# A change to a kernel

A Trainium2 kernel in raw Bass. Each change is traced through the code before it is run; then its result is given, and at the end why.

## The inputs

From the reference program:

~~~python
D_MODEL = 1024
BATCH = 1
SEQ = 128
DEPTH = 2
DEC_BATCH = 1
DEC_SEQ = 256
PAST_LEN = 128
GRID_W = 64
HEAD_DIM = 64
NA_HEADS = 4
NA_WIDTH = NA_HEADS * HEAD_DIM
NA_WIN_ROWS = 8
NA_WIN_COLS = 16
NA_QBLK_COLS = 16
NA_KBLK_COLS = NA_QBLK_COLS + NA_WIN_COLS
SC_WIDTH = 256
DA_HEADS = 4
DA_DIM = 64
DA_QK_WIDTH = 2 * DA_HEADS * DA_DIM
DA_V_WIDTH = DA_HEADS * 2 * DA_DIM
MIX_WIDTH = NA_WIDTH + SC_WIDTH + DA_V_WIDTH
IN_WIDTH = 3 * NA_WIDTH + 3 * SC_WIDTH + 2 * DA_QK_WIDTH + DA_V_WIDTH
IN_SPLITS = (NA_WIDTH, 2 * NA_WIDTH, 3 * NA_WIDTH,
             3 * NA_WIDTH + SC_WIDTH, 3 * NA_WIDTH + 2 * SC_WIDTH, 3 * NA_WIDTH + 3 * SC_WIDTH,
             3 * NA_WIDTH + 3 * SC_WIDTH + DA_QK_WIDTH, 3 * NA_WIDTH + 3 * SC_WIDTH + 2 * DA_QK_WIDTH)
QBLK = 128
ROPE_BASE = 10000.0
N_EXPERTS = 16
N_EXPERT_GROUPS = 4
EXPERTS_PER_GROUP = N_EXPERTS // N_EXPERT_GROUPS
TOP_K = 2
D_EXPERT = 256
DEEPNORM_ALPHA = (2 * DEPTH) ** 0.25
LN_EPS = 1e-5
def setup_inputs(seed: int = 0) -> dict:
    key = jax.random.key(seed)
    def nrm(i, shape, std):
        return jax.random.normal(jax.random.fold_in(key, i), shape, jnp.float32) * std
    D = D_MODEL
    return {
        "x_prompt": nrm(0, (BATCH, SEQ, D), 1.0),
        "x_sample": nrm(1, (DEC_BATCH, DEC_SEQ, D), 1.0),
        "cache_na_k": nrm(2, (DEC_BATCH, DEPTH, PAST_LEN, NA_HEADS, HEAD_DIM), 1.0),
        "cache_na_v": nrm(3, (DEC_BATCH, DEPTH, PAST_LEN, NA_HEADS, HEAD_DIM), 1.0),
        "cache_da_k": nrm(4, (DEC_BATCH, DEPTH, PAST_LEN, 2 * DA_HEADS, DA_DIM), 1.0),
        "cache_da_v": nrm(5, (DEC_BATCH, DEPTH, PAST_LEN, DA_HEADS, 2 * DA_DIM), 1.0),
        "c": nrm(6, (DEC_BATCH, D), 1.0),
        "c_ctx": nrm(7, (D,), 1.0),
        "w_mod": nrm(8, (DEPTH, D, 6 * D), 0.5 * D ** -0.5),
        "b_mod": nrm(9, (DEPTH, 6 * D), 0.02),
        "w_in": nrm(10, (DEPTH, D, IN_WIDTH), D ** -0.5),
        "na_rel_bias": nrm(11, (DEPTH, NA_HEADS, 2 * NA_WIN_ROWS - 1, 2 * NA_WIN_COLS - 1), 0.1),
        "sc_conv_w": nrm(12, (DEPTH, 3, SC_WIDTH), 3 ** -0.5),
        "sc_conv_b": nrm(13, (DEPTH, SC_WIDTH), 0.02),
        "da_lambda": nrm(14, (DEPTH, 4, DA_DIM), 0.1),
        "da_norm_g": 1.0 + nrm(15, (DEPTH, 2 * DA_DIM), 0.02),
        "w_out": nrm(16, (DEPTH, MIX_WIDTH, D), DEEPNORM_BETA * MIX_WIDTH ** -0.5),
        "ln1_g": 1.0 + nrm(17, (DEPTH, D), 0.02),
        "ln1_b": nrm(18, (DEPTH, D), 0.02),
        "w_router": nrm(19, (D, N_EXPERTS), D ** -0.5),
        "b_router": nrm(20, (N_EXPERTS,), 0.01),
        "moe_w1": nrm(21, (DEPTH, N_EXPERTS, D, D_EXPERT), D ** -0.5),
        "moe_w3": nrm(22, (DEPTH, N_EXPERTS, D, D_EXPERT), D ** -0.5),
        "moe_w2": nrm(23, (DEPTH, N_EXPERTS, D_EXPERT, D), DEEPNORM_BETA * D_EXPERT ** -0.5),
        "ln2_g": 1.0 + nrm(24, (DEPTH, D), 0.02),
        "ln2_b": nrm(25, (DEPTH, D), 0.02),
    }
def setup_inputs(seed=0):
    import zlib
    import numpy as np
    out = dict(_drawn_inputs(seed))
    spreads = {}
    factors = {'cache_na_k': 7.546,
     'cache_na_v': 6.631,
     'na_rel_bias': 64.0,
     'sc_conv_b': 30.94,
     'da_lambda': 4.216,
     'da_norm_g': 28.77,
     'b_router': 2.704}
    for name, (base, spread) in spreads.items():
        noise = np.random.default_rng([zlib.crc32(name.encode()), seed]).standard_normal(out[name].shape)
        drawn = base * np.exp(spread * noise) if base else spread * noise
        out[name] = __import__('jax').numpy.asarray(drawn.astype(out[name].dtype))
    for name, factor in factors.items():
        out[name] = (out[name] * factor).astype(out[name].dtype)
    return out
~~~

## The kernel

This version passes the check below. Parts that the changes do not touch are left out, as marked.

~~~python
from contextlib import ExitStack
import numpy as np
import concourse.bass as bass
from concourse import mybir
ALU = mybir.AluOpType
ACT = mybir.ActivationFunctionType
AX = mybir.AxisListType
F32 = mybir.dt.float32
BF16 = mybir.dt.bfloat16
U32 = mybir.dt.uint32
P = 128
D = 1024
KC = D // P
DEPTH = 2
TILES = 3
T = TILES * P
LAT = 2 * P
GRID_W = 64
DA_HEADS = 4
NA_HEADS = 4
DH = 64
E = 16
# ... lines 23 to 30 left out
SCALE = DH ** -0.5
# ... lines 32 to 40 left out
COLS = BLOCKS + 1
# ... lines 42 to 45 left out
VALUES = 3
# ... lines 47 to 55 left out
SLOT_BANK = {"A": 0, "B": 2, "C": 4, "D": 6, "E": 7}
STEPS = [("da", h, t) for h in range(DA_HEADS) for t in range(TILES)] + \
        [("na", h, t) for h in range(NA_HEADS) for t in range(TILES)]
N_STEPS = len(STEPS)
MIX_DELAY = 4
# ... lines 61 to 69 stand in the diff
            order.append(("rope", n - 1))
    return order
def projected(n):
    return (n % VALUES, n // VALUES) if n < KEY0 else (VALUES + (n - KEY0) // 2, (n - KEY0) % 2)
# ... lines 74 to 79 stand in the diff
    jobs += [(("score", 0), "A"), (("score", 1), "B")]
    mixes = 0
    for i, (kind, h, t) in enumerate(STEPS):
        if i + 2 < N_STEPS:
            jobs.append((("score", i + 2), "ABC"[(i + 2) % 3]))
        jobs.append((("probT", i), "D"))
        if i > 0:
            last, g, u = STEPS[i - 1]
            if u == 0:
                jobs.append((("out", last, g), "E"))
            if last == "da" and u == 2:
                jobs.append((("mod", 2 + g), "D"))
        if mixes < DA_HEADS and i == 3 * mixes + 2 + MIX_DELAY:
            jobs.append((("mixT", mixes), "D"))
# ... lines 94 to 100 stand in the diff
    for name, slot in jobs:
        assert name not in plan, name
        plan[name] = (slot, turn[slot])
        turn[slot] += 1
    return plan, turn
def hybrid_step_kernel(nc, walls, experts_in, x_in, cond_in, cache_in, bias_in, conv_in, lam_in, lamc_in, gain_in,
                       ln_in, router_in, brouter_in, bmod_in, bmod1_in, const_in,
                       y_prompt, y_sample, new_na_k, new_na_v, new_da_k, new_da_v):
    plan, turns = psum_plan()
# ... lines 110 to 112 left out
    with ExitStack() as ctx:
        def sb(name, shape, dt=F32):
            return ctx.enter_context(nc.sbuf_tensor(name, shape, dt))
        def sem(name):
            return ctx.enter_context(nc.semaphore(name))
# ... lines 118 to 128 left out
        bias = attn[:, 0:1536].rearrange("p (h s c) -> p h s c", h=NA_HEADS, s=6)
        probs = attn[:, 1536:3840].rearrange("p (b m k) -> p b m k", b=3, m=2)
        probT = attn[:, 3840:4608].rearrange("p (b k t) -> p b k t", b=2, k=3)
        mod2_b = attn[:, 0:4096].rearrange("p (c v d) -> p c v d", c=2, v=2)
        gate_b = sb("gate_b", [P, 2, D])
        ln_b = sb("ln_b", [P, 2, D])
        wide = sb("wide", [P, 1280])
        mrow = sb("mrow", [P, 4, 256])
        bmod1 = sb("bmod1", [P, DEPTH, 2, KC])
        modT = sb("modT", [P, 2, 2, KC])
# ... lines 139 to 161 left out
        stats = sb("stats", [P, 6, 2, 6])
        mv = sb("mv", [P, 6, 2])
        lnv = sb("lnv", [P, 6, 3])
        half = sb("half", [P, 4])
# ... lines 166 to 177 left out
        psum = ctx.enter_context(nc.psum_tensor("psum", [P, 8, 512], F32))
# ... lines 179 to 183 left out
        xn = act_a
        h2 = shared[:, 0:3072].rearrange("p (t d) -> p t d", t=TILES)
        mix = tail[:, 0:TILES * D].rearrange("p (c t) -> p c t", c=8)
        hT = act_b.rearrange("p (k t) -> p k t", k=KC)
# ... lines 188 to 198 left out
        full = {s: sem(f"full_{s}") for s in SLOT_BANK}
        free = {s: sem(f"free_{s}") for s in SLOT_BANK}
        dve_done, act_done, pool_done = sem("dve_done"), sem("act_done"), sem("pool_done")
# ... lines 202 to 204 left out
        ln_in_s = sem("ln_in")
# ... lines 206 to 219 stand in the diff
        max_ready, prob_ready, av_done = sem("max_ready"), sem("prob_ready"), sem("av_done")
        ms_ready, rms_ready, on_ready, mix_sc = sem("ms_ready"), sem("rms_ready"), sem("on_ready"), sem("mix_sc")
        y_half = sem("y_half")
        h2_ready, h2_stored = sem("h2_ready"), sem("h2_stored")
# ... lines 224 to 238 left out
        def bank(name, n=1):
            b = SLOT_BANK[plan[name][0]]
            return psum[:, b:b + n, :] if n > 1 else psum[:, b, :]
        def claim(eng, L, name):
            slot, turn = plan[name]
            eng.wait_ge(free[slot], L * turns[slot] + turn + 1)
        def produced(ins, name):
            ins.then_inc(full[plan[name][0]], 1)
        def await_product(eng, L, name):
            slot, turn = plan[name]
            eng.wait_ge(full[slot], L * turns[slot] + turn + 1)
        def read_out(ins, name):
            ins.then_inc(free[plan[name][0]], 1)
        def await_read(eng, L, name):
            slot, turn = plan[name]
            eng.wait_ge(free[slot], L * turns[slot] + turn + 2)
        def before_last(L):
            return L.with_bounds(min_val=0, max_val=DEPTH - 2)
        def chain(eng, done):
            at = [0]
            def restart():
                at[0] = 0
                eng.sem_clear(done)
            def link(ins):
                at[0] += 1
                ins.then_inc(done, 1)
# ... lines 265 to 271 stand in the diff
        def stop_here(eng, name):
            eng.sem_inc(passed[name], 1)
        block = ctx.enter_context(nc.Block())
        @block.sync
        def _(sp):
# ... lines 277 to 280 left out
            sp.dma_start(bmod1[:, :, :, :], bmod1_in).then_inc(const_in_s, 16)
# ... lines 282 to 287 left out
            with sp.Fori(0, DEPTH) as L:
# ... lines 289 to 324 left out
                for m in range(1, PAIRS):
# ... lines 326 to 339 left out
                    with sp.Else():
                        if m > 1:
                            sp.wait_ge(pair_done, L * STAGES + (m + 1))
                        for q in buffers:
                            sp.sem_inc(up_in[q], 16)
                            sp.sem_inc(down_in[q], 16)
        @block.tensor
        def _(pe):
# ... lines 348 to 355 left out
            def mod_vector(L, v):
                claim(pe, L, ("mod", v))
                column_groups(bank(("mod", v))[:, 0:256], range(4), lambda g: item(L, MODS0 + 4 * (v - 2) + g))
                pe.drain().then_inc(full[plan[("mod", v)][0]], 1)
# ... lines 360 to 372 left out
            def first_mods_T(layer):
                pe.wait_ge(mod1_rows, layer + 1)
                for v in range(2):
                    for c in range(2):
                        ins = pe.transpose(ps_mod1T[:, v, c, :], mrow1[:, v, c * P:(c + 1) * P], ident)
                ins.then_inc(mod1T_full, 1)
# ... lines 379 to 381 left out
            def project(L, n, w):
# ... lines 383 to 386 left out
                if n < KEY0 and n % VALUES == 0:
                    await_read(pe, L, ("hT", part))
# ... lines 389 to 401 left out
            def rope(L, c):
                await_read(pe, L, ("proj", KEY0 + c))
                claim(pe, L, ("rope", c))
                src = kT[:, c, :] if c < 4 else qT[:, c - 4, :]
                ins = pe.matmul(bank(("rope", c))[:, 0:LAT], swap, src[:, P:P + LAT], start=True, stop=True)
                produced(ins, ("rope", c))
            def score(L, i):
                kind, h, t = STEPS[i]
# ... lines 410 to 432 left out
            def prob_transposes(L, i):
                kind, h, t = STEPS[i]
# ... lines 435 to 437 left out
            def attend(L, i):
                kind, h, t = STEPS[i]
# ... lines 440 to 458 left out
                if t == 2:
                    pe.drain().then_inc(full[plan[name][0]], 1)
            def out_proj(L, t):
# ... lines 462 to 478 left out
                if t == 2:
                    pe.drain().then_inc(full[plan[name][0]], 1)
                else:
                    produced(ins, name)
            def router_T(L, t):
                pe.wait_ge(h2_ready, 3 * L + t + 1)
                claim(pe, L, ("h2T", t))
                transposes(("h2T", t), KC, lambda k: h2[:, t, :].rearrange("p (a k) -> p a k", k=KC)[:, :, k])
            def router(L, t):
                await_read(pe, L, ("h2T", t))
# ... lines 489 to 560 left out
            for s in SLOT_BANK:
                pe.sem_inc(free[s], 1)
            for s in (pair_done, xT_full, up_full, hidT_full, down_full):
                pe.sem_inc(s, 1)
# ... lines 565 to 568 left out
            with pe.Fori(0, DEPTH) as L:
                w = {}
                for kind, n in projection_order():
                    if kind == "hT":
                        pe.wait_ge(pre_xn, 3 * L + n + 1)
                        claim(pe, L, (kind, n))
# ... lines 575 to 581 stand in the diff
                transposes("cacheT", 6, lambda c: cache[:, c * P:(c + 1) * P])
                for n in range(KEY0 + 9, KEY0 + 12):
                    await_read(pe, L, ("proj", n))
                claim(pe, L, "kout")
# ... lines 586 to 589 left out
                for i, (kind, h, t) in enumerate(STEPS):
# ... lines 591 to 597 left out
                    if mixes < DA_HEADS and i == 3 * mixes + 2 + MIX_DELAY:
                        pe.wait_ge(on_ready, 4 * L + mixes + 1)
                        claim(pe, L, ("mixT", mixes))
                        transposes(("mixT", mixes), 3, lambda k: on[:, k, :])
                        mixes += 1
                attend(L, N_STEPS - 1)
# ... lines 604 to 624 stand in the diff
                place = bank("place")
                for t in range(TILES):
                    for s in range(t + 1):
                        pe.matmul(place[:, t * E:(t + 1) * E], ones if s < t else utri, maskb[:, s * E:(s + 1) * E],
                                  start=(s == 0), stop=(s == t), skip_group_check=True)
                for t in range(TILES):
# ... lines 631 to 636 stand in the diff
                    ins = pe.matmul(bank("index")[:, 0:2 * COLS], sel[:, n, :],
                                    where[:, n, :, :].rearrange("p a b -> p (a b)"),
                                    start=(n == 0), stop=(n == 2 * TILES - 1))
                produced(ins, "index")
# ... lines 641 to 656 left out
        def _(act):
            restart, link = chain(act, act_done)
            copy = ACT.Copy
            def pre_normalise(layer, t):
# ... lines 661 to 680 stand in the diff
                piece, piece_half = PIECES[item]
                await_product(act, L, name)
                if piece in V_COL:
                    col = V_COL[piece] + 256 * piece_half
                    ins = act.activation(v_sb[:, part, col:col + 256], bank(name)[:, 0:256], copy)
                elif piece in KCH:
                    ins = act.activation(kT[:, KCH[piece] + 2 * piece_half + part, 0:T], bank(name)[:, 0:T], copy)
                else:
                    ins = act.activation(qT[:, QCH[piece] + 2 * piece_half + part, :], bank(name)[:, 0:T], copy,
                                         scale=SCALE if piece in ("daq", "naq") else 1.0)
# ... lines 691 to 693 left out
            act.activation(conds[:, 0, :, :], condv[:, :, :], ACT.Exp, scale=-1.0).then_inc(cond_exp, 1)
            for s in (xT_ready, up_exp, hidT_ready):
                act.sem_inc(s, 1)
            act.sem_inc(yo_ready, 2)
            act.sem_inc(yo_stored, 32)
# ... lines 699 to 712 stand in the diff
                act.activation(lams[:, 2:4], lams[:, 0:2], ACT.Exp).then_inc(lam_exp, 1)
                await_product(act, L, "cacheT")
                read_out(act.activation(kT[:, :, 384:512], bank("cacheT", 2).rearrange("p a b -> p (a b)")[:, 0:768]
                                        .rearrange("p (c t) -> p c t", c=6), copy), "cacheT")
                await_product(act, L, "kout")
# ... lines 718 to 723 left out
                def exps(i):
                    kind, h, t = STEPS[i]
                    nk = P if t == 0 else 384
                    act.wait_ge(max_ready, N_STEPS * L + i + 1)
                    if i >= 3:
                        await_product(act, L, ("probT", i - 3))
                    n = 2 if kind == "da" else 1
                    for m in range(n):
                        src = bank(("score", i), 2)[:, m, 0:nk]
# ... lines 733 to 735 left out
                def probT_out(i):
                    kind, h, t = STEPS[i]
                    n = 1 if t == 0 else 3
                    name = ("probT", i)
                    await_product(act, L, name)
# ... lines 741 to 744 left out
                def head_out(i):
                    kind, h, t = STEPS[i]
                    name = ("out", kind, h)
                    await_product(act, L, name)
# ... lines 749 to 760 left out
                def mod_store(h):
                    act.wait_ge(mrow_ready, 4 * L + h + 1)
                    for c in range(2):
                        act.dma_start(mod_d[c, h, :].rearrange("(g n) -> g n", g=4),
                                      mrow[c:c + 97:32, h, :]).then_inc(mod_stored, 16)
                exps(0)
                mixes = 0
                for i in range(N_STEPS):
# ... lines 769 to 775 left out
                    if mixes < DA_HEADS and i == 3 * mixes + 2 + MIX_DELAY:
                        name = ("mixT", mixes)
                        await_product(act, L, name)
# ... lines 779 to 781 left out
                def h2T_out(t):
                    name = ("h2T", t)
                    await_product(act, L, name)
                    read_out(act.activation(hT[:, :, t * P:(t + 1) * P],
                                            bank(name, 2).rearrange("p a (b q) -> p (a b) q", q=P), copy), name)
                    act.wait_ge(h2_ready, 3 * L + t + 1)
                    act.dma_start(h2_d[t * P:(t + 1) * P, :], h2[:, t, :]).then_inc(h2_stored, 16)
                def logit_exps(t):
# ... lines 790 to 806 stand in the diff
                h2T_out(2)
# ... lines 808 to 816 left out
                def up_exps(i):
                    act.wait_ge(up_full, i + 1)
                    act.wait_ge(hid_ready, i)
                    act.activation(silu, psD[:, 0:DE], ACT.Exp, scale=-1.0).then_inc(up_exp, 1)
# ... lines 821 to 824 left out
                def block_out(after, j):
# ... lines 826 to 829 left out
                    act.dma_start(moe_d[bass.ds(j * P, P), :], yo).then_inc(yo_stored, 16)
# ... lines 831 to 841 left out
                act.wait_ge(gates_ready, L + 1)
# ... lines 843 to 857 stand in the diff
            act.wait_ge(x_out, 48)
            act.wait_ge(state_out, 64 * DEPTH + 16)
        @block.vector
        def _(dve):
            restart, link = chain(dve, dve_done)
            tt, ts, stt = dve.tensor_tensor, dve.tensor_scalar, dve.scalar_tensor_tensor
            def norm_stats(L, n, src):
                for half_n in range(2):
                    ins = dve.bn_stats(stats[:, n % 3, half_n, :], src[:, 512 * half_n:512 * half_n + 512])
                    link(ins)
                dve.bn_aggr(mv[:, n % 3, :], stats[:, n % 3, :, :].rearrange("p a b -> p (a b)")).then_inc(stats_ready, 1)
            def pre_stats(t):
                for half_n in range(2):
                    ins = dve.bn_stats(stats[:, 3 + t, half_n, :], x[:, t, 512 * half_n:512 * half_n + 512])
                    link(ins)
                dve.bn_aggr(mv[:, 3 + t, :], stats[:, 3 + t, :, :].rearrange("p a b -> p (a b)")).then_inc(pre_mv, 1)
            def mod_out(L, v):
                name = ("mod", v)
# ... lines 876 to 882 stand in the diff
            link(dve.memset(tab[:, T_NONE:T_NONE + 1], 0.0))
            dve.sem_inc(hid_ready, 1)
            dve.sem_inc(gained, 1)
            dve.sem_inc(silu_step, 3)
            link(dve.memset(condT[:, :, :], 0.0))
            link(dve.memset(half[:, 0:3], -0.5))
            dve.memset(half[:, 3:4], EPS).then_inc(cond_ready, 1)
            dve.wait_ge(cond_in_s, 16)
            dve.wait_ge(cond_exp, 1)
            link(ts(conds[:, 1, :, :], conds[:, 0, :, :], 1.0, None, ALU.add))
            link(dve.reciprocal(conds[:, 0, :, :], conds[:, 1, :, :]))
            tt(condT[:, :, 0:2], condv[:, :, :].rearrange("p c k -> p k c"),
               conds[:, 0, :, :].rearrange("p c k -> p k c"), ALU.mult).then_inc(cond_ready, 1)
            dve.wait_ge(x_in_s[0], 16)
            pre_stats(0)
            def first_mods_rows(layer):
                dve.wait_ge(mod1_full, layer + 1)
                dve.tensor_copy(mrow1[:, :, :], ps_mod1).then_inc(mod1_rows, 1)
            def first_mods_out(layer, b):
                dve.wait_ge(mod1T_full, layer + 1)
                for c in range(2):
                    for v in range(2):
                        ins = tt(modT[:, c, v, :].rearrange("p (g h) -> p g h", h=2),
                                 ps_mod1T[:, v, :, c::32].rearrange("p h g -> p g h"),
                                 b[:, v, :].rearrange("p (g h) -> p g h", h=2), ALU.add)
                ins.then_inc(mod1_biased, 1)
                dve.wait_ge(mod1_biased, layer + 1)
                ts(modT[:, :, 1, :], modT[:, :, 1, :], 1.0, None, ALU.add).then_inc(mod1_ready, 1)
            first_mods_rows(0)
            dve.wait_ge(const_in_s, 32)
            first_mods_out(0, bmod1[:, 0, :, :])
            for t in (1, 2):
                dve.wait_ge(x_in_s[t], 16)
                pre_stats(t)
            dve.wait_ge(router_in_s, 48)
            dve.tensor_copy(constb[:, 0:P], wide[:, 0:P]).then_inc(constb_ready, 1)
            dve.memset(constb[:, P:2 * P], 1.0).then_inc(constb_ready, 1)
            dve.tensor_copy(constb[:, 2 * P:3 * P], wide[:, P:2 * P]).then_inc(constb_ready, 1)
# ... lines 921 to 937 stand in the diff
                    dve.tensor_reduce(lams[:, a:a + 1], wide[:, 64 * a:64 * a + 64], AX.X, ALU.add).then_inc(lam_dot, 1)
                dve.wait_ge(lam_dot, 2 * L + 2)
                for c in range(8):
                    name = ("rope", c)
                    await_product(dve, L, name)
                    src = (kT[:, c, :] if c < 4 else qT[:, c - 4, :])[:, P:P + LAT]
# ... lines 944 to 946 left out
                    tt(src, src, wide[:, 0:LAT], ALU.add).then_inc(roped, 1)
# ... lines 948 to 952 left out
                def row_max(i):
                    kind, h, t = STEPS[i]
                    nk = P if t == 0 else 384
                    name = ("score", i)
                    await_product(dve, L, name)
# ... lines 958 to 968 left out
                def probabilities(i):
                    kind, h, t = STEPS[i]
# ... lines 971 to 974 left out
                    if kind == "da":
# ... lines 976 to 978 left out
                        stt(p[:, 0, :], p[:, 0, :], r[:, 0:1], p[:, 1, :], ALU.mult, ALU.subtract).then_inc(prob_ready, 1)
                    else:
                        link(dve.reciprocal(r[:, 0:1], rsum[:, i % 3, 0:1]))
                        ts(p[:, 0, :], p[:, 0, :], r[:, 0:1], None, ALU.mult).then_inc(prob_ready, 1)
                def head_scale(h):
                    dve.wait_ge(rms_ready, 4 * L + h + 1)
                    if h:
                        await_product(dve, L, ("mixT", h - 1))
# ... lines 987 to 989 left out
                    dve.sem_inc(on_ready, 1)
                def conv(c):
# ... lines 992 to 998 left out
                    dve.sem_inc(mix_sc, 1)
# ... lines 1000 to 1011 left out
                def residual(t, tmp):
# ... lines 1013 to 1021 stand in the diff
                    await_product(dve, L, name)
                    ins = tt(wide[:, 0:D], bank(name, 2).rearrange("p a b -> p (a b)"), gate_b[:, min(t, 1), :], ALU.mult)
                    read_out(ins, name)
# ... lines 1025 to 1027 left out
                def last_residual(half_n):
# ... lines 1029 to 1031 left out
                    else:
                        await_product(dve, L, name)
# ... lines 1034 to 1037 left out
                    else:
                        read_out(ins, name)
                        await_read(dve, L, name)
                    link(stt(x[:, t, c], x[:, t, c], ALPHA, wide[:, c], ALU.mult, ALU.add))
                    link(dve.bn_stats(stats[:, (3 + 2 * t) % 3, half_n, :], x[:, t, c]))
                    if half_n == 1:
# ... lines 1044 to 1056 stand in the diff
                dve.wait_ge(mod2_in, 16 * (L + 1))
                modulate(0)
                first_residual(1)
                last_residual(0)
                first_gain(1)
# ... lines 1062 to 1071 stand in the diff
                    return rt[:, n, :].rearrange("p (g j) -> p g j", j=4)
                def ranks(val, n_out, a, b):
# ... lines 1074 to 1084 left out
                for t in range(TILES):
                    await_read(dve, L, ("logit", t))
# ... lines 1087 to 1091 left out
                link(ts(v16(4), v16(4), 2.0, None, ALU.is_lt))
                link(tt(v16(5), v16(4), v16(3), ALU.mult))
                link(dve.tensor_reduce(rt[:, 6, 0:TILES * GROUPS], v44(5), AX.X, ALU.add))
                ranks(rt[:, 6, 0:TILES * GROUPS], rt[:, 7, 0:TILES * GROUPS].rearrange("p (t g) -> p t g", g=4), 0, 1)
                link(ts(rt[:, 7, 0:TILES * GROUPS], rt[:, 7, 0:TILES * GROUPS], 1.0, None, ALU.is_lt))
# ... lines 1097 to 1102 stand in the diff
                link(tt(v16(9).rearrange("p (t e) -> p t e", t=TILES), v16(9).rearrange("p (t e) -> p t e", t=TILES),
                        st[:, 3:6].rearrange("p (t u) -> p t u", u=1).broadcast_to([P, TILES, E]), ALU.mult))
                await_product(dve, L, "place")
                tokens = rt[:, 2, 0:E]
                read_out(dve.tensor_copy(rt[:, :, :].rearrange("p n e -> p (n e)")[:, TILES * E:(2 * TILES + 1) * E],
# ... lines 1108 to 1130 left out
                dve.sem_inc(who_ready, 1)
# ... lines 1132 to 1172 left out
                dve.sem_inc(sel_ready, 1)
# ... lines 1174 to 1181 left out
                dve.sem_inc(table_ready, 1)
                await_product(dve, L, "index")
                src = bank("index")[:, 0:2 * COLS]
# ... lines 1185 to 1190 left out
                dve.sem_inc(gates_ready, 1)
                first = dve.value_load(tabu[0:1, T_FIRST:T_FIRST + 1], min_val=1, max_val=BLOCKS * DEPTH + 1)
                count = dve.value_load(tabu[0:1, T_COUNT:T_COUNT + 1], min_val=1, max_val=BLOCKS)
                with dve.Fori(0, count) as j:
                    i = j + first
                    dve.wait_ge(up_exp, i + 1)
                    ts(silu, silu, 1.0, None, ALU.add).then_inc(silu_step, 1)
# ... lines 1198 to 1204 left out
                def combine(t):
                    a, b = fetched[2 * t], fetched[2 * t + 1]
                    dve.wait_ge(first_gated, 3 * L + t + 1)
                    dve.wait_ge(pick_in[2 * t + 1], 16 * (L + 1))
                    link(stt(a, b, gates[:, 1, t:t + 1], a, ALU.mult, ALU.add))
                    link(tt(a, a, gate_b[:, min(t, 1), :], ALU.mult))
                    residual(t, a)
# ... lines 1212 to 1226 stand in the diff
            def rstd(L, n):
                pool.wait_ge(stats_ready, 9 * L + n - 2)
                reciprocal_root(n % 3, rstd_ready)
            def pre_rstd_of(layer, t):
                pool.wait_ge(pre_mv, 3 * layer + t + 1)
# ... lines 1232 to 1238 stand in the diff
                pool.dma_start(cache[:, :], cache_in[l]).then_inc(layer_in_s, 16)
                pool.dma_start(convp[:, :, :], conv_in[l]).then_inc(layer_in_s, 16)
                pool.dma_start(lamv[:, :, :], lam_in[l].partition_broadcast(P)).then_inc(layer_in_s, 16)
                pool.dma_start(lamc[:, :], lamc_in[l].partition_broadcast(P)).then_inc(layer_in_s, 16)
                pool.dma_start(gain[:, :], gain_in[l].partition_broadcast(P)).then_inc(layer_in_s, 16)
                for g in range(4):
                    pool.dma_start(mrow[32 * g:32 * g + 32, :, :], bmod_in[l, g].partition_broadcast(32)).then_inc(bmod_in_s, 16)
# ... lines 1246 to 1250 left out
            pool.dma_start(bias[:, :, :, :], bias_in[0]).then_inc(layer_bias_in, 16)
            pool.sem_inc(gcol_ready, 1)
            with pool.Fori(0, DEPTH) as L:
                restart()
                pool.wait_ge(gained, 6 * L + 1)
                stop_here(pool, "pool")
                pool.dma_start(ln_b[:, :, :], ln_in[L, 0:2].partition_broadcast(P)).then_inc(ln_in_s, 16)
# ... lines 1258 to 1261 left out
                with pool.If(L < 1):
                    pool.wait_ge(ln_in_s, 16)
                    pool.wait_ge(roped, 8)
                    for q in range(4):
                        pool.dma_start(moe_d.rearrange("(b p) d -> p b d", p=P)[:, BLOCKS // 4 * q:BLOCKS // 4 * (q + 1), :],
                                       ln_b[:, 0:1, :].broadcast_to([P, BLOCKS // 4, D])).then_inc(filled, 16)
                    pool.wait_ge(filled, 64)
                for h in range(DA_HEADS):
# ... lines 1270 to 1272 left out
                    pool.tensor_tensor(msr[:, 2, :], msr[:, 1, :], half[:, 0:3], ALU.pow).then_inc(rms_ready, 1)
# ... lines 1274 to 1278 left out
                pool.dma_start(mod2_b[:, :, :, :], mod_d[:, 1:3, :].partition_broadcast(P)).then_inc(mod2_in, 16)
                for n in range(3, 9):
                    rstd(L, n)
                pool.wait_ge(h2_ready, 3 * L + 3)
                stop_here(pool, "pool")
                pool.dma_start(ln_b[:, :, :], ln_in[L, 2:4].partition_broadcast(P)).then_inc(ln_in_s, 16)
                pool.dma_start(gate_b[:, :, :], mod_d[:, 3, :].partition_broadcast(P)).then_inc(gate2_in, 16)
                pool.wait_ge(h2_stored, 16 * 3 * (L + 1))
                await_read(pool, L, "index")
# ... lines 1288 to 1291 left out
                with pool.Fori(0, count + 1) as j:
                    i = j + first + L
                    pool.wait_ge(xT_full, i)
                    pool.tensor_copy(gcol[:, :], gidx[:, bass.ds(j, 1)]).then_inc(gcol_ready, 1)
                    pool.wait_ge(gcol_ready, i + 1)
                    stop_here(pool, "pool")
                    pool.indirect_dma_start(xg, None, h2_d[:, :],
                                            bass.IndirectOffsetOnAxis(gcol[:, 0:1], 0)).then_inc(xg_in, 16)
# ... lines 1300 to 1306 left out
                for t in range(TILES):
                    for a in range(2):
# ... lines 1309 to 1324 stand in the diff
                    pool.dma_start(bias[:, :, :, :], bias_in[before_last(L) + 1]).then_inc(layer_bias_in, 16)
# ... lines 1326 to 1370 left out
        for n, (piece, half) in enumerate(PIECES):
# ... lines 1372 to 1393 left out
    ins = {
        "weights": _weights(a(w_mod), a(w_in), a(w_out)),
        "experts": _experts(a(moe_w1), a(moe_w3), a(moe_w2)),
        "x": np.concatenate([a(x_prompt)[0], a(x_sample)[0]]).reshape(TILES, P, D),
        "cond": np.stack([a(c_ctx), a(c)[0]]).reshape(2, P, KC).transpose(1, 0, 2),
        "cache": cache,
# ... lines 1400 to 1411 left out
    ins = {k: np.ascontiguousarray(v) for k, v in ins.items()}
# ... lines 1413 to 1422 left out
~~~

## The check

Each version is built for the chip and then run in the instruction-level simulator with its race detector on. The run must end, and the outputs must be finite and agree with the reference within bounds. A version can fail by a data race, a semaphore race, a deadlock, NaN or inf, wrong values, a read of memory that it has not written, or a refusal by the build. The simulator fills memory that was never written with NaN and refuses most reads of bytes that still belong to an earlier tile.

## Change 1, to the kernel above

~~~diff
--- before.py
+++ after.py
@@ -61,9 +61,13 @@
 def projection_order():
     order = []
     for n in range(KEY0):
-        if n < TILES:
-            order.append(("hT", n))
+        if n == 0:
+            order.append(("hT", 0))
         order.append(("proj", n))
+        if n % VALUES == 0 and n // VALUES < TILES - 1:
+            order.append(("xn", n // VALUES + 1))
+        if n % VALUES == 1 and n // VALUES < TILES - 1:
+            order.append(("hT", n // VALUES + 1))
     for n in range(2 * (len(PIECES) - VALUES)):
         order.append(("proj", KEY0 + n))
         if 0 < n <= ROPES:
@@ -74,6 +78,8 @@
 def psum_plan():
     jobs, at = [], 0
     for name in projection_order():
+        if name[0] == "xn":
+            continue
         jobs.append((name, "DE"[name[1] % 2] if name[0] == "rope" else "BCA"[at % 3]))
         at += name[0] != "rope"
     jobs += [("cacheT", "C"), ("kout", "B")]
@@ -94,7 +100,7 @@
             mixes += 1
     jobs += [(("y", t), "ABC"[t]) for t in range(TILES)]
     for t in range(TILES):
-        jobs += [(("h2T", t), "ABC"[t]), (("logit", t), "DED"[t])]
+        jobs += [(("h2T", t), "ABC"[t]), (("logit", t), "E")]
     jobs.append(("place", "E"))
     jobs.append(("index", "D"))
     turn, plan = {s: 0 for s in SLOT_BANK}, {}
@@ -206,14 +212,13 @@
         cond_exp, cond_ready = sem("cond_exp"), sem("cond_ready")
         constb_ready = sem("constb_ready")
         lam_dot, lam_exp = sem("lam_dot"), sem("lam_exp")
-        stats_ready, rstd_ready, xn_ready = sem("stats_ready"), sem("rstd_ready"), sem("xn_ready")
+        stats_ready, rstd_ready = sem("stats_ready"), sem("rstd_ready")
         pre_mv, pre_rstd, pre_xn = sem("pre_mv"), sem("pre_rstd"), sem("pre_xn")
         gained = sem("gained")
         mrow_ready, mod_stored = sem("mrow_ready"), sem("mod_stored")
         mod1_full, mod1_rows, mod1T_full, mod1_biased, mod1_ready = (
             sem(n) for n in ("mod1_full", "mod1_rows", "mod1T_full", "mod1_biased", "mod1_ready"))
         gate1_in, mod2_in, gate2_in = sem("gate1_in"), sem("mod2_in"), sem("gate2_in")
-        hT_second = sem("hT_second")
         roped = sem("roped")
         kout_ready, state_out = sem("kout_ready"), sem("state_out")
         bias_ready = sem("bias_ready")
@@ -265,7 +270,7 @@
                 eng.wait_ge(done, at[0])
             return restart, link
         ps_mod1 = psum[:, 6, :].rearrange("p (v n) -> p v n", v=2)
-        ps_mod1T = psum[:, 7, :].rearrange("p (v c r) -> p v c r", v=2, c=2)
+        ps_mod1T = psum[:, 6, :].rearrange("p (v c r) -> p v c r", v=2, c=2)
         psA, psB, psC, psD = (psum[:, 0:2, :].rearrange("p a b -> p (a b)"), psum[:, 2, :],
                               psum[:, 4:6, :].rearrange("p a b -> p (a b)"), psum[:, 6, :])
         passed = {e: sem(f"passed_{e}") for e in ("sp", "pe", "act", "pool")}
@@ -575,7 +580,7 @@
                         transposes((kind, n), KC, lambda k: xn[:, n, :].rearrange("p (a k) -> p a k", k=KC)[:, :, k])
                     elif kind == "rope":
                         rope(L, n)
-                    else:
+                    elif kind == "proj":
                         project(L, n, w)
                 pe.wait_ge(layer_in_s, (L + 1) * 16 * 5)
                 claim(pe, L, "cacheT")
@@ -604,21 +609,17 @@
                 for t in range(TILES):
                     out_proj(L, t)
                 with pe.If(L < DEPTH - 1):
-                    claim(pe, L, ("logit", 0))
+                    claim(pe, L, "index")
                     first_mods(lambda j: item(L, NEXT0 + j), (range(4),))
                 router_T(L, 0)
                 router_T(L, 1)
-                with pe.If(L < DEPTH - 1):
-                    claim(pe, L, ("logit", 1))
-                    first_mods_T(L + 1)
                 pe.wait_ge(router_in_s, 48)
                 router(L, 0)
-                with pe.If(L < DEPTH - 1):
-                    pe.wait_ge(mod1_ready, L + 2)
-                    stop_here(pe, "pe")
                 router(L, 1)
                 router_T(L, 2)
                 router(L, 2)
+                with pe.If(L < DEPTH - 1):
+                    first_mods_T(L + 1)
                 pe.wait_ge(constb_ready, 3)
                 pe.wait_ge(mask_ready, L + 1)
                 claim(pe, L, "place")
@@ -631,6 +632,9 @@
                     ins = pe.matmul(place[:, TILES * E:TILES * E + E], ones, maskb[:, t * E:(t + 1) * E],
                                     start=(t == 0), stop=(t == TILES - 1), skip_group_check=True)
                 produced(ins, "place")
+                with pe.If(L < DEPTH - 1):
+                    pe.wait_ge(mod1_ready, L + 2)
+                    stop_here(pe, "pe")
                 pe.wait_ge(sel_ready, L + 1)
                 claim(pe, L, "index")
                 for n in range(2 * TILES):
@@ -661,20 +665,16 @@
                 act.wait_ge(pre_rstd, 3 * layer + t + 1)
                 act.activation(xn[:, t, :], x[:, t, :], ACT.Identity, scale=lnv[:, 3 + t, 1:2],
                                bias=lnv[:, 3 + t, 2:3]).then_inc(pre_xn, 1)
-            def normalise(L, n, src, dst):
-                act.wait_ge(rstd_ready, 9 * L + n - 2)
-                act.activation(dst, src, ACT.Identity, scale=lnv[:, n % 3, 1:2],
-                               bias=lnv[:, n % 3, 2:3]).then_inc(xn_ready, 1)
-            def modulated(t, first_k):
+            def modulated(t):
                 src, c = bank(("hT", t), 2).rearrange("p a b -> p (a b)"), min(t, 1)
-                for k in range(first_k, KC):
+                for k in range(KC):
                     ins = act.activation(hT[:, k, t * P:(t + 1) * P], src[:, k * P:(k + 1) * P],
                                          ACT.Identity, scale=modT[:, c, 1, k:k + 1], bias=modT[:, c, 0, k:k + 1])
                 return ins
             def modulate_first(layer):
                 act.wait_ge(mod1_ready, layer + 1)
                 await_product(act, layer, ("hT", 0))
-                read_out(modulated(0, 0), ("hT", 0))
+                read_out(modulated(0), ("hT", 0))
             def project_out(L, n):
                 name = ("proj", n)
                 item, part = projected(n)
@@ -699,14 +699,14 @@
             act.sem_inc(state_out, 16)
             pre_normalise(0, 0)
             modulate_first(0)
-            pre_normalise(0, 1)
-            pre_normalise(0, 2)
             with act.Fori(0, DEPTH) as L:
                 restart()
                 for kind, n in projection_order():
                     if kind == "hT" and n > 0:
                         await_product(act, L, (kind, n))
-                        modulated(n, KC // 2).then_inc(hT_second, 1)
+                        read_out(modulated(n), (kind, n))
+                    elif kind == "xn":
+                        pre_normalise(L, n)
                     elif kind == "proj":
                         project_out(L, n)
                 act.wait_ge(lam_dot, 2 * L + 2)
@@ -790,17 +790,7 @@
                     name = ("logit", t)
                     await_product(act, L, name)
                     read_out(act.activation(rt[:, 0, t * E:(t + 1) * E], bank(name)[:, 0:E], ACT.Exp, scale=-1.0), name)
-                def post_norm(t):
-                    normalise(L, 3 + 2 * t, x[:, t, :], x[:, t, :])
-                def pre_norm(t):
-                    normalise(L, 4 + 2 * t, x[:, t, :], h2[:, t, :])
-                post_norm(0)
-                pre_norm(0)
-                post_norm(1)
-                pre_norm(1)
-                post_norm(2)
                 h2T_out(0)
-                pre_norm(2)
                 h2T_out(1)
                 logit_exps(0)
                 logit_exps(1)
@@ -843,15 +833,9 @@
                 for t in range(TILES):
                     act.wait_ge(pick_in[2 * t], 16 * (L + 1))
                     act.activation(fetched[2 * t], fetched[2 * t], copy, scale=gates[:, 0, t:t + 1]).then_inc(first_gated, 1)
-                normalise(L, 9, x[:, 0, :], x[:, 0, :])
-                normalise(L, 10, x[:, 1, :], x[:, 1, :])
                 with act.If(L < DEPTH - 1):
                     pre_normalise(L + 1, 0)
                     modulate_first(L + 1)
-                normalise(L, 11, x[:, 2, :], x[:, 2, :])
-                with act.If(L < DEPTH - 1):
-                    for t in (1, 2):
-                        pre_normalise(L + 1, t)
             for t in range(TILES):
                 act.wait_ge(gained, 6 * (DEPTH - 1) + 3 + t + 2)
                 act.dma_start(y_prompt if t == 0 else y_sample[(t - 1) * P:t * P, :], x[:, t, :]).then_inc(x_out, 16)
@@ -876,7 +860,10 @@
                 if v == 2:
                     dve.wait_ge(bmod_in_s, 64 * (L + 1))
                 await_product(dve, L, name)
-                link(tt(mrow[:, v - 2, :], bank(name)[:, 0:256], mrow[:, v - 2, :], ALU.add))
+                if v == 4:
+                    link(stt(mrow[:, v - 2, :], bank(name)[:, 0:256], 1.0, mrow[:, v - 2, :], ALU.add, ALU.add))
+                else:
+                    link(tt(mrow[:, v - 2, :], bank(name)[:, 0:256], mrow[:, v - 2, :], ALU.add))
                 dve.sem_inc(free[plan[name][0]], 1)
                 dve.sem_inc(mrow_ready, 1)
             link(dve.memset(tab[:, :], 1.0))
@@ -921,17 +908,6 @@
             dve.wait_ge(constb_ready, 3)
             with dve.Fori(0, DEPTH) as L:
                 restart()
-                dve.wait_ge(mod1_ready, L + 1)
-                for t in (1, 2):
-                    name = ("hT", t)
-                    await_product(dve, L, name)
-                    c = min(t, 1)
-                    for k in range(KC // 2):
-                        ins = ts(hT[:, k, t * P:(t + 1) * P], bank(name, 2).rearrange("p a b -> p (a b)")[:, k * P:(k + 1) * P],
-                                 modT[:, c, 1, k:k + 1], modT[:, c, 0, k:k + 1], ALU.mult, ALU.add)
-                    link(ins)
-                    dve.wait_ge(hT_second, 2 * L + t)
-                    dve.sem_inc(free[plan[name][0]], 1)
                 dve.wait_ge(layer_in_s, (L + 1) * 16 * 5)
                 link(tt(wide[:, 0:128].rearrange("p (a b) -> p a b", a=2), lamv[:, 0:3:2, :], lamv[:, 1:4:2, :], ALU.mult))
                 for a in range(2):
@@ -1013,9 +989,14 @@
                     ins = stt(x[:, t, :], x[:, t, :], ALPHA, tmp, ALU.mult, ALU.add)
                     link(ins)
                 dve.wait_ge(gate1_in, 16 * (L + 1))
-                def gain_bias(t):
-                    link(tt(x[:, t, :], x[:, t, :], ln_b[:, 0, :], ALU.mult))
-                    link(tt(x[:, t, :], x[:, t, :], ln_b[:, 1, :], ALU.add))
+                def centred(t, n, to, by):
+                    link(stt(to, x[:, t, :], mv[:, n % 3, 0:1], by, ALU.subtract, ALU.mult))
+                def scaled(L, n, to, plus):
+                    dve.wait_ge(rstd_ready, 9 * L + n - 2)
+                    return stt(to, to, lnv[:, n % 3, 1:2], plus, ALU.mult, ALU.add)
+                def gain_bias(t, n):
+                    centred(t, n, x[:, t, :], ln_b[:, 0, :])
+                    link(scaled(L, n, x[:, t, :], ln_b[:, 1, :]))
                     dve.sem_inc(gained, 1)
                 def first_residual(t):
                     name = ("y", t)
@@ -1044,13 +1025,11 @@
                         dve.bn_aggr(mv[:, (3 + 2 * t) % 3, :], stats[:, (3 + 2 * t) % 3, :, :].rearrange("p a b -> p (a b)"))\
                             .then_inc(stats_ready, 1)
                 def first_gain(t):
-                    dve.wait_ge(xn_ready, 9 * L + 1 + 2 * t)
-                    gain_bias(t)
+                    gain_bias(t, 3 + 2 * t)
                     norm_stats(L, 4 + 2 * t, x[:, t, :])
                 def modulate(t):
-                    dve.wait_ge(xn_ready, 9 * L + 2 + 2 * t)
-                    link(stt(h2[:, t, :], mod2_b[:, min(t, 1), 1, :], 1.0, h2[:, t, :], ALU.add, ALU.mult))
-                    tt(h2[:, t, :], h2[:, t, :], mod2_b[:, min(t, 1), 0, :], ALU.add).then_inc(h2_ready, 1)
+                    centred(t, 4 + 2 * t, h2[:, t, :], mod2_b[:, min(t, 1), 1, :])
+                    scaled(L, 4 + 2 * t, h2[:, t, :], mod2_b[:, min(t, 1), 0, :]).then_inc(h2_ready, 1)
                 dve.wait_ge(ln_in_s, (2 * L + 1) * 16)
                 first_residual(0)
                 first_gain(0)
@@ -1062,10 +1041,9 @@
                 last_residual(1)
                 modulate(1)
                 first_gain(2)
+                modulate(2)
                 with dve.If(L < DEPTH - 1):
                     first_mods_rows(L + 1)
-                    first_mods_out(L + 1, bmod1[:, bass.ds(before_last(L) + 1, 1), :, :].rearrange("p u v k -> p (u v) k"))
-                modulate(2)
                 def v16(n):
                     return rt[:, n, :]
                 def v44(n):
@@ -1097,6 +1075,8 @@
                 link(tt(v44(8), v44(4), rt[:, 7, 0:TILES * GROUPS].rearrange("p (g u) -> p g u", u=1)
                         .broadcast_to([P, TILES * GROUPS, 4]), ALU.mult))
                 dve.tensor_copy(maskb[:, :], v16(8)).then_inc(mask_ready, 1)
+                with dve.If(L < DEPTH - 1):
+                    first_mods_out(L + 1, bmod1[:, bass.ds(before_last(L) + 1, 1), :, :].rearrange("p u v k -> p (u v) k"))
                 link(tt(v16(9), v16(8), v16(2), ALU.mult))
                 link(dve.tensor_reduce(st[:, 0:3], v16(9).rearrange("p (t e) -> p t e", t=TILES), AX.X, ALU.add))
                 link(dve.reciprocal(st[:, 3:6], st[:, 0:3]))
@@ -1212,15 +1192,11 @@
                     norm_stats(L, 9 + t, x[:, t, :])
                 dve.wait_ge(gate2_in, 16 * (L + 1))
                 dve.wait_ge(ln_in_s, (2 * L + 2) * 16)
-                combine(0)
-                combine(1)
-                dve.wait_ge(gained, 6 * L + 5)
-                pre_stats(0)
-                combine(2)
-                for t in (1, 2):
-                    dve.wait_ge(xn_ready, 9 * L + 7 + t)
-                    gain_bias(t)
-                    pre_stats(t)
+                for t in range(TILES):
+                    combine(t)
+                    gain_bias(t, 9 + t)
+                    with dve.If(L < DEPTH - 1):
+                        pre_stats(t)
         @block.gpsimd
         def _(pool):
             restart, link = chain(pool, pool_done)
@@ -1232,7 +1208,11 @@
                 reciprocal_root(3 + t, pre_rstd)
             def reciprocal_root(b, done):
                 link(pool.tensor_tensor(lnv[:, b, 0:1], mv[:, b, 1:2], half[:, 3:4], ALU.add))
-                link(pool.tensor_tensor(lnv[:, b, 1:2], lnv[:, b, 0:1], half[:, 0:1], ALU.pow))
+                root = pool.tensor_tensor(lnv[:, b, 1:2], lnv[:, b, 0:1], half[:, 0:1], ALU.pow)
+                if done is rstd_ready:
+                    root.then_inc(done, 1)
+                    return
+                link(root)
                 pool.tensor_scalar(lnv[:, b, 2:3], mv[:, b, 0:1], lnv[:, b, 1:2], -1.0, ALU.mult, ALU.mult)\
                     .then_inc(done, 1)
             def layer_loads(l):
@@ -1309,16 +1289,10 @@
                         pool.indirect_dma_start(fetched[2 * t + a], None, moe_d[:, :],
                                                 bass.IndirectOffsetOnAxis(ridx[:, a, t:t + 1], 0))\
                             .then_inc(pick_in[2 * t + a], 16)
-                pool.wait_ge(ln_in_s, (2 * L + 2) * 16)
-                rstd(L, 9)
-                pool.wait_ge(xn_ready, 9 * L + 7)
-                link(pool.tensor_tensor(x[:, 0, :], x[:, 0, :], ln_b[:, 0, :], ALU.mult))
-                pool.tensor_tensor(x[:, 0, :], x[:, 0, :], ln_b[:, 1, :], ALU.add).then_inc(gained, 1)
-                rstd(L, 10)
-                pre_rstd_of(L + 1, 0)
-                rstd(L, 11)
-                for t in (1, 2):
-                    pre_rstd_of(L + 1, t)
+                for t in range(TILES):
+                    rstd(L, 9 + t)
+                    with pool.If(L < DEPTH - 1):
+                        pre_rstd_of(L + 1, t)
                 with pool.If(L < DEPTH - 1):
                     pool.wait_ge(pair_done, (L + 1) * STAGES + 1)
                     stop_here(pool, "pool")
~~~

### Trace

1. Hunks, in the diff's order:
 - `projection_order`: adds "xn" entries and moves hT1 and hT2 later. `psum_plan`: skips "xn" and puts every logit in slot E (bank 7).
 - Semaphores: `xn_ready` and `hT_second` are removed.
 - `ps_mod1T`: bank 7 becomes bank 6.
 - PE: dispatch by `elif kind == "proj"`; the early claim becomes "index"; `first_mods_T` and the `mod1_ready` wait move later.
 - ACT: `normalise` is gone, `modulated` covers all 8 chunks, and `pre_normalise(L, n)` moves into the loop.
 - DVE: `mod_out` adds 1 at v == 4; the hT half is dropped; `centred`/`scaled` replace the ACT normalisation; `first_mods_out` moves; the tail becomes a loop with `pre_stats` under an If.
 - Pool: `reciprocal_root` returns early for `rstd_ready`; the tail becomes a loop with `pre_rstd_of` under an If.

2. Projection order, by hand. With KEY0 = 9 (three value pieces by three tiles, as `projected` implies): hT0, proj0, xn1, proj1, hT1, proj2, proj3, xn2, proj4, hT2, proj5 and on. proj3 needs hT1 and proj6 needs hT2; both precede. Slots run hT0 B, proj0 C, proj1 A, hT1 B, proj2 C, proj3 A, proj4 B, hT2 C. Can PE and ACT wait on each other? PE at hT1 waits `pre_xn >= 3L+2`; ACT reaches xn1 after reading proj0, which PE issued before. ACT reads hT1 before proj2, so proj3's `await_read` is met. No cycle here.

3. Bank 6 shared by `ps_mod1` and `ps_mod1T`. PE transposes only after `pe.wait_ge(mod1_rows, layer + 1)`, and that increment rides on the DVE copy out of `ps_mod1`. Before the loop, rope 0 is the first D user; it follows projections of hT, which ACT makes after `act.wait_ge(mod1_ready, layer + 1)`, hence after DVE read `ps_mod1T`. In layer 0 the early `claim(pe, L, "index")` needs every mod, probT and mixT of D read, all produced earlier on PE. The later use of "index" follows `pe.wait_ge(mod1_ready, L + 2)`. Ordered.

4. Logits on E. PE runs router(0), router(1), router_T(2), router(2). router(1) claims E after ACT's `logit_exps(0)`, which follows h2T_out(0) and h2T_out(1), both fed earlier. "place" takes the next turn of E. `first_mods_T` needs `first_mods_rows`, which follows modulate(2); DVE's `first_mods_out` follows the mask, which needs logit 2, issued by PE before `first_mods_T`. The chain runs one way.

5. `mv` and `lnv` reuse, slots n % 3. n = 3 (slot 0) is consumed in first_gain(0) before n = 6 is made; n = 4 (slot 1) is consumed in modulate(0) before last_residual(1) writes n = 7; n = 5 (slot 2) before n = 8. Pool's read of `mv` ends before `rstd_ready`, and each `scaled` waits for that value: n = 3 waits 9L+1, n = 11 waits 9L+9. The early return drops only `lnv[..., 2:3]` for b below 3, which no printed remaining line reads.

6. Arithmetic. `centred` gives (x − mean)·gain and `scaled` multiplies by rstd and adds bias: the same normalisation. In `modulate` the row `mod2_b[..., 1, :]` is `mod_d` row 2, which is v == 4, where the 1 is now added. Consistent.

7. Fewer waits before the next layer. ACT no longer waits for combine(1) or combine(2) before entering layer 1, so proj0 may write `v_sb`, and modulate_first may write hT tile 0, while combine(1) runs. Does `fetched` share those bytes? The definitions of `fetched`, `v_sb`, `act_a` and `act_b` are left out, so this stays open.

8. The DVE tail. `chain` counts in Python: `at[0] += 1`, `ins.then_inc(done, 1)`, `eng.wait_ge(done, at[0])`. `restart` zeroes both only at the top of the `Fori` body. That body is emitted once with L a runtime value (`before_last(L)` bounds it), so each wait carries a constant. Now
 `with dve.If(L < DEPTH - 1): pre_stats(t)`
 puts two `link(ins)` calls inside a runtime branch. Let the count be k after gain_bias(0). The branch advances `at[0]` to k+2.
 L = 0: the branch runs, `dve_done` reaches k+2, and combine(1)'s first link waits k+3 and gets it.
 L = 1 = DEPTH − 1: the branch is skipped and `dve_done` stays at k. combine(1)'s first link raises it to k+1 and then waits for k+3. Does any other line raise `dve_done`? It is the private semaphore of DVE's chain, and the If has no Else to add the missing 2. DVE stops there.

9. The Pool tail has the same shape. In t = 0, rstd(9) links once, count m. `pre_rstd_of` calls `reciprocal_root(3 + t, pre_rstd)`, which links twice: `at[0]` is m+2. In L = 1 the branch is skipped; rstd(10)'s first link would raise `pool_done` to m+1 and wait for m+3. Pool in fact halts earlier on `stats_ready >= 9L+8`, because DVE never reaches norm_stats(10). Either halt alone suffices.

10. Do the other new branches carry links? `first_mods_rows` and `first_mods_out` use `mod1_rows`, `mod1_biased` and `mod1_ready` with no link, and ACT's `pre_normalise` and `modulate_first` show none. The removed code called `pre_stats` and `pre_rstd_of` outside any If, so the old counts agreed in both layers.

11. Consequence. ACT's final `act.wait_ge(gained, 6 * (DEPTH - 1) + 3 + t + 2)` for t = 1 needs gained 12. `gained` starts at 1 and gets 6 per layer, so before layer 1's tail it is 10 and after gain_bias(0) it is 11. It never reaches 12, so y_sample is never stored.

12. Weighing. The aliasing question of step 7 is only possible and rests on unseen lines. The hang of step 8 is certain on every schedule, in the second layer after the first tile's combine. The forecast is that the run stops with DVE waiting on its own `dve_done`, two short.

Verdict before the run: it deadlocks (chance of passing: 4 in 100).

### Result

The version failed with a data race.

~~~text
RaceCondition: Single-core race (core 0)
READ(mv) without proper synchronization with prior op WRITE(mv) which is DVE instruction #195, but this READ is only synchronized with DVE instructions through #194.
Prior Instruction I-3890 : DVE BNStatsAggregate wait:S[dve_done]>=93 out=[dt.float32@mv_set:[[12, 128], [1, 2]]] in=[dt.float32@stats_set:[[72, 128], [1, 12]]]  update:S[stats_ready]++1
Current Instruction I-3891 : DVE TensorScalarPtr out=[dt.float32@x_set:[[3072, 128], [1, 1024]]] in=[dt.float32@x_set:[[3072, 128], [1, 1024]], dt.float32@mv_set:[[12, 128], [1, 1]], dt.float32@ln_b_set:[[2048, 128], [1, 1024]]] op0=AluOpType.subtract reverse0=False op1=AluOpType.mult reverse1=False apply_transpose=False is_tensor_scalar_addr=False is_scalar_tensor_tensor=True is_tensor_tensor_scan=False negate_second_output=False  update:S[dve_done]++1
~~~

## Trying a fix

The message sets a DVE read of `mv` (I-3891, the `stt` of `centred`) against the `bn_aggr` before it (I-3890, DVE #195). Synchronisation reaches only #194. `bn_aggr` raises `stats_ready`, not `dve_done`. The removed `xn_ready` wait ordered this write for DVE through Pool and ACT; `centred` now reads the mean with no wait, and `scaled` waits only afterwards. The repair needs the count Pool uses, `9 * L + n - 2`; placed in `centred`, it covers `gain_bias` in both halves and `modulate`.

Steps 8 and 9 remain true: skipping `pre_stats(t)` or `pre_rstd_of(L + 1, t)` in the last layer leaves two emitted links uncounted. Calling both unconditionally, as before, realigns the constants and undoes only the two branch lines at fault.

~~~diff
--- before.py
+++ after.py
@@ -991,4 +991,5 @@
                 dve.wait_ge(gate1_in, 16 * (L + 1))
                 def centred(t, n, to, by):
+                    dve.wait_ge(stats_ready, 9 * L + n - 2)
                     link(stt(to, x[:, t, :], mv[:, n % 3, 0:1], by, ALU.subtract, ALU.mult))
                 def scaled(L, n, to, plus):
@@ -1196,6 +1197,5 @@
                     combine(t)
                     gain_bias(t, 9 + t)
-                    with dve.If(L < DEPTH - 1):
-                        pre_stats(t)
+                    pre_stats(t)
         @block.gpsimd
         def _(pool):
@@ -1292,6 +1292,5 @@
                 for t in range(TILES):
                     rstd(L, 9 + t)
-                    with pool.If(L < DEPTH - 1):
-                        pre_rstd_of(L + 1, t)
+                    pre_rstd_of(L + 1, t)
                 with pool.If(L < DEPTH - 1):
                     pool.wait_ge(pair_done, (L + 1) * STAGES + 1)
~~~

For n = 3 to 11 the wait asks for 1 to 9 above 9L, exactly the increments DVE has made by then, so it cannot stall. With both branches gone, `pre_mv` ends at 9, which Pool's last wait needs, and the chain counts agree in both layers. The remaining risk is the aliasing of step 7: ACT enters the next layer earlier, and `fetched` may share bytes with its targets. Passing is more likely than not. Chance of passing: 72 in 100.

The patched version passed the check.

The run confirms the three hunks together; nothing was run on a chip. The wait cures the race, while the branch hunks, proven by no run alone, mend the hang by count. They give up skipping the last layer's `pre_stats` and `pre_rstd_of`; an Else adding 2 to `dve_done` and `pool_done` was another place. "exactly the increments" is false for n = 6: it asks for 4 after `last_residual(1)` has made the fifth. The counts for n = 3 and n = 5 rest on `first_residual`, part of which is left out.

## Why change 1 failed

On Vector, queue order alone does not order a read after the write just before it; the detector asks for a wait that covers the write, or an explicit drain, between the two. Before the change Pool, not Vector, read `mv`, ACT read the `lnv` made from it, and `xn_ready` closed the loop. The Trainium skill's VectorE page states that a per-partition statistic from `tensor_reduce`, used as the next op's scalar operand with no semaphore between, was read stale on trn2. A chip could therefore read the mean stale too; that was not run.

The trace in hindsight. Step 5 missed the fault, though what it tests holds. It tests slot reuse, Pool's read, and `rstd_ready` before `scaled`. It never tests the write of `mv` against its first new reader, `centred`, on the same engine. The printed `norm_stats` shows a `bn_aggr` with no `link`, and the diff's `centred` has no wait before its `stt`.

The skipped-branch arithmetic of steps 8 and 9 stands by the printed lines, but no run showed the hang: the race is reported first, and the patched version mends both at once. Step 12's forecast was wrong: the race, which it does not weigh, is met first. The aliasing that step 7 left open did not fail the patched version.

To carry over. When a read moves onto the engine that wrote its data, find the wait between that write and the first reader on that engine. A removed cross-engine wait may have been the only thing ordering them.
